# A change to a kernel

A Trainium2 kernel in raw Bass for eight cores. Each change is traced through the code before it is run; then its result is given, and at the end why.

## The inputs

From the reference program:

~~~python
D_MODEL = 2048
BATCH = 4
SEQ = 2048
DEPTH = 1
DEC_BATCH = 128
DEC_SEQ = 1
D_RNN = D_MODEL // 2
RNN_HEADS = 8
RNN_HD = D_RNN // RNN_HEADS
CONV_W = 4
LRU_C = 8.0
D_MLSTM = D_MODEL // 2
MLSTM_HEADS = 4
MLSTM_HD = D_MLSTM // MLSTM_HEADS
CHUNK = 128
N_MEM = 256
X_HEADS = 4
X_HD = D_MODEL // X_HEADS
D_FF = 4 * D_MODEL
EPS = 1e-6
OFF_RX = 0
OFF_RG = OFF_RX + D_RNN
OFF_MU = OFF_RG + D_RNN
OFF_MV = OFF_MU + D_MLSTM
OFF_MO = OFF_MV + D_MLSTM
OFF_MI = OFF_MO + D_MLSTM
OFF_MF = OFF_MI + MLSTM_HEADS
D_IN = OFF_MF + MLSTM_HEADS
def setup_inputs(seed: int = 0) -> dict:
    key = jax.random.key(seed)
    ks = iter(jax.random.split(key, 64))
    def nrm(shape, scale=1.0):
        return jax.random.normal(next(ks), shape, jnp.float32) * scale
    def gain(shape):
        return 1.0 + nrm(shape, 0.01)
    Dp = DEPTH
    lam_a = jax.random.uniform(next(ks), (Dp, D_RNN), jnp.float32, 0.9, 0.999)
    return {
        'x_prompt': nrm((BATCH, SEQ, D_MODEL)),
        'x_sample': nrm((DEC_BATCH, DEC_SEQ, D_MODEL)),
        'mem_prompt': nrm((BATCH, N_MEM, D_MODEL)),
        'state_rglru_h': nrm((Dp, DEC_BATCH, D_RNN), 0.5),
        'state_rglru_conv': nrm((Dp, DEC_BATCH, CONV_W - 1, D_RNN)),
        'state_mlstm_C': nrm((Dp, DEC_BATCH, MLSTM_HEADS, MLSTM_HD, MLSTM_HD), 0.1),
        'state_mlstm_n': nrm((Dp, DEC_BATCH, MLSTM_HEADS, MLSTM_HD), 0.1),
        'state_mlstm_m': nrm((Dp, DEC_BATCH, MLSTM_HEADS)),
        'state_mlstm_conv': nrm((Dp, DEC_BATCH, CONV_W - 1, D_MLSTM)),
        'cache_mem_k': nrm((Dp, DEC_BATCH, N_MEM, X_HEADS, X_HD)),
        'cache_mem_v': nrm((Dp, DEC_BATCH, N_MEM, X_HEADS, X_HD)),
        'g_mix': gain((Dp, D_MODEL)),
        'w_in': nrm((Dp, D_MODEL, D_IN), D_MODEL ** -0.5),
        'conv_rnn_w': nrm((Dp, CONV_W, D_RNN), CONV_W ** -0.5),
        'conv_rnn_b': nrm((Dp, D_RNN), 0.01),
        'lru_wa': nrm((Dp, RNN_HEADS, RNN_HD, RNN_HD), RNN_HD ** -0.5),
        'lru_ba': nrm((Dp, RNN_HEADS, RNN_HD), 0.01),
        'lru_wx': nrm((Dp, RNN_HEADS, RNN_HD, RNN_HD), RNN_HD ** -0.5),
        'lru_bx': nrm((Dp, RNN_HEADS, RNN_HD), 0.01),
        'lru_lambda': jnp.log(lam_a) - jnp.log1p(-lam_a),
        'g_rnn_out': gain((Dp, D_RNN)),
        'conv_ml_w': nrm((Dp, CONV_W, D_MLSTM), CONV_W ** -0.5),
        'conv_ml_b': nrm((Dp, D_MLSTM), 0.01),
        'ml_wq': nrm((Dp, MLSTM_HEADS, MLSTM_HD, MLSTM_HD), MLSTM_HD ** -0.5),
        'ml_wk': nrm((Dp, MLSTM_HEADS, MLSTM_HD, MLSTM_HD), MLSTM_HD ** -0.5),
        'ml_bi': nrm((Dp, MLSTM_HEADS), 0.1),
        'ml_bf': jnp.linspace(3.0, 6.0, MLSTM_HEADS, dtype=jnp.float32)[None, :] + nrm((Dp, MLSTM_HEADS), 0.1),
        'g_ml_out': gain((Dp, MLSTM_HD)),
        'w_out': nrm((Dp, D_MODEL, D_MODEL), D_MODEL ** -0.5),
        'g_xattn': gain((Dp, D_MODEL)),
        'g_mem': gain((Dp, D_MODEL)),
        'w_cq': nrm((Dp, D_MODEL, D_MODEL), D_MODEL ** -0.5),
        'w_mk': nrm((Dp, D_MODEL, D_MODEL), D_MODEL ** -0.5),
        'w_mv': nrm((Dp, D_MODEL, D_MODEL), D_MODEL ** -0.5),
        'w_co': nrm((Dp, D_MODEL, D_MODEL), D_MODEL ** -0.5),
        'g_ffn': gain((Dp, D_MODEL)),
        'w_up': nrm((Dp, D_MODEL, D_FF), D_MODEL ** -0.5),
        'w_down': nrm((Dp, D_FF, D_MODEL), D_FF ** -0.5),
        'g_final': gain((D_MODEL,)),
    }
~~~

## The kernel

This version passes the check below. Parts that the changes do not touch are left out, as marked.

~~~python
import numpy as np
from contextlib import ExitStack
import concourse.bass as bass
import concourse.mybir as mybir
from concourse.bass_utils import run_bass_kernel_spmd
F32 = mybir.dt.float32
BF16 = mybir.dt.bfloat16
AF = mybir.ActivationFunctionType
ALU = mybir.AluOpType
AX = mybir.AxisListType
EPS = 1e-6
NS = 16
TILES = [(0, 512), (512, 512)]
SCL = float(512 ** -0.5)
NT = 1024 + NS
TM = [(0, 347), (347, 347), (694, 346)]
P_GMIX, P_GXA, P_GMEM, P_GFFN, P_GFIN = 0, 16, 32, 48, 64
P_CRW, P_CRB, P_LBA, P_LBX, P_LAM, P_GRN = 80, 112, 120, 128, 136, 144
# ... lines 19 to 22 left out
        self.sem = es.enter_context(nc.semaphore(name))
# ... lines 24 to 27 left out
    def up(self, *mark, by=1):
        self.n += by
        if mark:
            self.note(*mark)
        return by
# ... lines 33 to 35 left out
    def at(self, *mark):
        return self.known[(self.name,) + mark] if self.known else 1
class Plan:
    def __init__(self, nc, at, end):
        self.nc, self.at, self.end = nc, at, end
    def put(self, name, shape, dt, parts=128):
        size = 4 if dt == F32 else 2
        for s in shape:
            size *= s
        t = self.nc.alloc_sbuf_tensor_at(name, [parts] + list(shape), dt, offset=self.at)
        self.at += (size + 63) // 64 * 64
        assert self.at <= self.end, (name, self.at, self.end)
        return t
# ... lines 49 to 54 left out
        before = self.taken.get(b)
# ... lines 56 to 60 left out
    def bank(self, key):
        return self.where[key]
def build_program(known, found):
# ... lines 64 to 112 left out
    with ExitStack() as es:
        def tally(name):
            return Tally(nc, es, name, known, found)
        PE, ACT, DVE, POOL = tally("pe_done"), tally("act_done"), tally("dve_done"), tally("pool_done")
# ... lines 117 to 132 left out
        PS = es.enter_context(nc.psum_tensor("ps", [128, 8, 512], F32))
# ... lines 134 to 142 left out
        prm = pm.put("prm", [NPRM], F32)
# ... lines 144 to 156 left out
        hcar = pm.put("hcar", [8], F32)
# ... lines 158 to 160 left out
        ccol, hcol, hba, hbx = cols[:, 0, :], cols[:, 1, :], cols[:, 2, :], cols[:, 3, :]
# ... lines 162 to 175 left out
        yT = p.put("yT", [16, NT], BF16)
        ssum = p.put("ssum", [NT], F32)
# ... lines 178 to 197 left out
        gel = p.put("gel", [4, 1024], BF16)
        rowqk = Plan(nc, off_gel, off_gel + 8192).put("rowqk", [2, 1024], F32, parts=16)
        off_C = p.at
        xc = [p.put("xc", [1024], F32) for _ in range(2)]
        xcb = p.put("xcb", [1024], BF16)
        rr, ii, mu = [p.put(n, [1024], F32) for n in ("rr", "ii", "mu")]
        off_RM = p.at
# ... lines 205 to 210 stand in the diff
        off_end = p.at
        ndv = Plan(nc, off_ub, off_B).put("ndv", [8, 257], F32)
        p = Plan(nc, off_C, off_RM)
# ... lines 214 to 217 left out
        hjunk = Plan(nc, p.at, off_RM).put("hjunk", [256], F32)
# ... lines 219 to 224 left out
        p = Plan(nc, off_C, off_RM)
# ... lines 226 to 233 left out
        p = Plan(nc, off_C, off_RM)
# ... lines 235 to 346 left out
        aux = Ring([3, 4, 5, 6, 7])
        pacc = Ring([0, 1, 2, 3, 4, 5])
        def tensor_program(e):
# ... lines 350 to 388 left out
                t.then_inc(PE.sem, PE.up(nm, "S", blk))
            def lru_gates(q, cg):
                e.wait_ge(DVE.sem, DVE.at("xcb", q, cg))
                for gi, W in enumerate((lwab, lwxb)):
                    for ti, (t0, n) in enumerate(TILES):
                        b = take(aux, ("ri", q, cg, gi, ti), ACT, "ri", q, cg, gi, ti)
                        e.matmul(PS[:, b, :], W[:, cg, :], xcb[:, t0:t0 + n], start=True, stop=True).then_inc(PE.sem, PE.up("ri", q, cg, gi, ti))
# ... lines 396 to 549 left out
                t.then_inc(PE.sem, PE.up("S", h, i))
# ... lines 551 to 680 left out
            e.wait_ge(DVE.sem, DVE.at("lru", 1, 7))
            for ti, (t0, n) in enumerate(TM):
                b = take(aux, ("rs", ti), ACT, "rs", ti)
                e.matmul(PS[:, b, 0:n], onesf[:, :], ssum[:, t0:t0 + n], start=True, stop=True).then_inc(PE.sem, PE.up("rs", ti))
# ... lines 685 to 851 left out
                            t.then_inc(PE.sem, PE.up("up", g, m, ti))
# ... lines 853 to 868 left out
        def scalar_program(e):
            e.wait_ge(in_const.sem, in_const.at())
            e.activation(ccol, prm[:, P_LAM:P_LAM + 8], AF.Abs).then_inc(ACT.sem, ACT.up())
            e.wait_ge(ACT.sem, ACT.n)
            e.activation(ccol, ccol, AF.Exp, scale=-1.0).then_inc(ACT.sem, ACT.up())
            e.wait_ge(ACT.sem, ACT.n)
            e.activation(ccol, ccol, AF.Ln, bias=1.0).then_inc(ACT.sem, ACT.up("ccol"))
            def x_chunk(q, c):
# ... lines 877 to 882 left out
                else:
                    e.activation(dst[:, c, 0:1024], ring[s][:, :], AF.Copy, scale=prm[:, P_GMIX + c:P_GMIX + c + 1]).then_inc(ACT.sem, ACT.up("xg", q, c))
                    e.wait_ge(ACT.sem, ACT.n)
                e.activation(ring[s][:, :], ring[s][:, :], AF.Square).then_inc(ACT.sem, ACT.up("xsq", q, c))
            def norm_roots(q):
                dst = nrep1 if q else nrep0
                for ti, (t0, n) in enumerate(TM if q else TILES):
                    e.wait_ge(PE.sem, PE.at("nrep", q, ti))
                    e.wait_ge(PE.sem, PE.at("rcol", q))
                    e.activation(dst[:, t0:t0 + n], PS[:, aux.bank(("nrep", q, ti)), 0:n], AF.Sqrt, scale=1.0 / 2048, bias=EPS).then_inc(ACT.sem, ACT.up("nrep", q, ti))
                e.activation(rcol[:, :], PS[:, aux.bank(("rcol", q)), 0:8], AF.Sqrt, scale=1.0 / 2048, bias=EPS).then_inc(ACT.sem, ACT.up("rcol", q))
            def gate_rows(q):
                R_B, R_A, R_e, R_g, R_s = rows1 if q else rows0
                e.wait_ge(DVE.sem, DVE.at("g", q, 2 if q else 1))
                e.activation(R_A[:, :], R_A[:, :], AF.Identity, bias=prm[0:4, P_BI:P_BI + 1]).then_inc(ACT.sem, ACT.up("R_A", q))
                e.activation(R_e[:, :], R_g[:, :], AF.Abs, bias=prm[0:4, P_BF:P_BF + 1]).then_inc(ACT.sem, ACT.up())
                e.wait_ge(ACT.sem, ACT.n)
                e.activation(R_e[:, :], R_e[:, :], AF.Exp, scale=-1.0).then_inc(ACT.sem, ACT.up())
                e.wait_ge(ACT.sem, ACT.n)
                e.activation(R_e[:, :], R_e[:, :], AF.Ln, bias=1.0).then_inc(ACT.sem, ACT.up("lf", q))
            def gate_exps(q):
                R_B, R_A, R_e, R_g, R_s = rows1 if q else rows0
                e.wait_ge(DVE.sem, DVE.at("R_g", q))
                e.activation(R_g[:, :], R_g[:, :], AF.Exp).then_inc(ACT.sem, ACT.up("R_g", q))
                if q:
                    e.wait_ge(DVE.sem, DVE.at("R_w"))
# ... lines 909 to 938 stand in the diff
                lru_a(q, cg)
                lru_mu(q, cg)
            def values(q, blk, ip):
                e.wait_ge(PE.sem, PE.at("v", q, blk, ip))
                e.wait_ge(DVE.sem, DVE.at("rcol", q))
                b = acc.bank(("v", q, blk, ip))
                for i2 in range(2):
                    i = ip * 2 + i2
                    t = e.activation(vtok[:, i, blk % 2, 0:256], PS[:, b, i2 * 256:(i2 + 1) * 256], AF.Copy, scale=rcol[:, i:i + 1])
                t.then_inc(ACT.sem, ACT.up("v", q, blk, ip))
            def out_gate(blk, ip):
                e.wait_ge(PE.sem, PE.at("o", 1, blk, ip))
                b = acc.bank(("o", 1, blk, ip))
                for i2 in range(2):
                    i = ip * 2 + i2
                    t = e.activation(ogt[:, i, blk % 2 * 256:blk % 2 * 256 + 256], PS[:, b, i2 * 256:(i2 + 1) * 256], AF.Sigmoid, scale=rcol[:, i:i + 1])
                t.then_inc(ACT.sem, ACT.up("o", 1, blk, ip))
            def convolution(q, pr):
                for j in range(4):
                    for ti, (t0, n) in enumerate(TILES):
                        e.wait_ge(PE.sem, PE.at("uc", q, pr, j, ti))
# ... lines 960 to 965 stand in the diff
            for c in range(16):
                x_chunk(0, c)
            norm_roots(0)
            gate_rows(0)
            for pr in range(2):
                if pr == 1:
                    e.wait_ge(PE.sem, PE.at("dC", 1, 7))
                for b2 in range(2):
                    blk, cg = pr * 2 + b2, pr * 4 + b2
                    values(0, blk, 0)
                    if b2 == 1:
                        lru_a(0, cg - 1)
                    values(0, blk, 1)
                    if b2 == 1:
                        lru_mu(0, cg - 1)
# ... lines 981 to 985 left out
                    lru_r(0, cg)
                    values(0, blk, 3)
                    lru_i(0, cg)
                lru_a(0, pr * 4 + 1)
                lru_mu(0, pr * 4 + 1)
                x_chunk(1, pr * 8 + 4)
                x_chunk(1, pr * 8 + 5)
                lru_all(0, pr * 4 + 2)
                x_chunk(1, pr * 8 + 6)
                x_chunk(1, pr * 8 + 7)
                lru_all(0, pr * 4 + 3)
# ... lines 997 to 1002 left out
            def queries(h):
                for gi, (dst, scl) in enumerate(((qT, 1.0), (kT, 1.0 / 16))):
                    for oc in range(2):
                        for ti, (t0, n) in enumerate(TILES):
                            e.wait_ge(PE.sem, PE.at("qk", h, gi, oc, ti))
                            e.activation(dst[:, oc, t0:t0 + n], PS[:, aux.bank(("qk", h, gi, oc, ti)), :], AF.Copy, scale=scl).then_inc(ACT.sem, ACT.up("qk", h, gi, oc, ti))
            def chunk(h, i):
                if i % 4 == 0:
# ... lines 1011 to 1015 left out
                    for i4 in range(4):
                        t = e.activation(PS[:, b, i4 * 128:(i4 + 1) * 128], PS[:, b, i4 * 128:(i4 + 1) * 128], AF.Relu, bias=gcols[:, i + i4, 0, h:h + 1])
                    t.then_inc(ACT.sem, ACT.up())
                    e.wait_ge(ACT.sem, ACT.n)
                    e.activation(Eh[:, :], PS[:, b, :], AF.Exp, scale=-1.0).then_inc(ACT.sem, ACT.up("Eh", h, i // 4))
                if i == 0:
# ... lines 1022 to 1024 left out
                    e.activation(Cb[0][:, :, :], C32[:, h, :, :], AF.Copy).then_inc(ACT.sem, ACT.up("Cb", h, 0))
                if i < 7:
# ... lines 1027 to 1029 left out
                    e.activation(Cb[(i + 1) % 2][:, :, :], C32[:, h, :, :], AF.Copy).then_inc(ACT.sem, ACT.up("Cb", h, i + 1))
            def head_squares(h):
                e.wait_ge(DVE.sem, DVE.at("nd", h, 7))
                e.activation(sm8[:, 0:8], ndv[:, :, 256], AF.Abs).then_inc(ACT.sem, ACT.up("abs", h))
                for i in range(8):
                    t = e.activation(hjunk[:, :], ndv[:, i, 0:256], AF.Square, accum_out=sm8[:, 16 + i:17 + i]).then_inc(ACT.sem, ACT.up("hsq", h, i))
# ... lines 1036 to 1039 left out
            def turned(h):
                if h == 2:
                    e.wait_ge(out_bm.sem, out_bm.at())
                for half in range(2):
                    e.wait_ge(PE.sem, PE.at("ytk", h, half))
                    b = aux.bank(("ytk", h, half))
                    for hf in range(2):
                        t = e.activation(yT[:, 8 + h * 2 + hf, half * 512:(half + 1) * 512], psb(b)[:, hf * 512:(hf + 1) * 512], AF.Copy)
                    t.then_inc(ACT.sem, ACT.up("yT", h, half))
            def gelus(blk, j, ti):
# ... lines 1050 to 1055 left out
                e.activation(gel[:, blk % 2 * 2 + j, t0:t0 + n1], gtmp[k % 2][:, 0:n1], AF.Gelu).then_inc(ACT.sem, ACT.up("gel", blk, j, ti))
# ... lines 1057 to 1075 left out
            def mem_squares(half):
                e.wait_ge(DVE.sem, DVE.at("mn", half))
                e.activation(memT[half][:, :, :], memT[half][:, :, :], AF.Square).then_inc(ACT.sem, ACT.up("msq", half))
            def mem_root():
                e.wait_ge(PE.sem, PE.at("msum"))
                e.activation(mrep[:, :], PS[:, aux.bank("msum"), 0:256], AF.Sqrt, scale=1.0 / 2048, bias=EPS).then_inc(ACT.sem, ACT.up("mrep"))
            def mem_values(jb):
# ... lines 1083 to 1086 left out
                for i in range(2):
                    t = e.activation(ost[jb % 4][:, i, :], PS[:, b, i * 256:(i + 1) * 256], AF.Copy, scale=mcol[:, i:i + 1])
                t.then_inc(ACT.sem, ACT.up("mv", jb))
            for pr in range(2):
# ... lines 1091 to 1107 left out
                else:
# ... lines 1109 to 1114 left out
                    lru_r(1, 0)
                    values(1, 2, 3)
                    lru_i(1, 0)
                    values(1, 3, 0)
                    lru_a(1, 0)
                    values(1, 3, 1)
                    lru_mu(1, 0)
                    values(1, 3, 2)
                    lru_out(0)
                    values(1, 3, 3)
                    lru_r(1, 1)
                    lru_i(1, 1)
                    lru_a(1, 1)
                    lru_mu(1, 1)
                    for blk in (2, 3):
                        for ip in range(4):
                            out_gate(blk, ip)
                            if (blk, ip) == (2, 2):
                                lru_out(1)
                    lru_all(1, 2)
                    lru_out(2)
                    lru_all(1, 3)
                    lru_out(3)
                convolution(1, pr)
                if pr == 1:
                    e.wait_ge(DVE.sem, DVE.at("ucS"))
                    e.activation(ucbS[:, :, :], ucS[:, :, :], AF.Silu).then_inc(ACT.sem, ACT.up("ucbS"))
                    for gi, (dst, scl) in enumerate(((qS, 1.0), (kS, 1.0 / 16))):
                        e.wait_ge(PE.sem, PE.at("qkS", gi))
                        e.activation(dst[:, :, :], PS[:, aux.bank(("qkS", gi)), 0:128].rearrange("p (c t) -> p c t", c=8), AF.Copy, scale=scl).then_inc(ACT.sem, ACT.up("qkS", gi))
                    for gi, scl in enumerate((1.0, 1.0 / 16)):
                        for pr2 in range(2):
                            e.wait_ge(PE.sem, PE.at("row", gi, pr2))
                            e.activation(rowqk[:, gi, pr2 * 512:(pr2 + 1) * 512], PS[0:16, aux.bank(("row", gi, pr2)), :], AF.Copy, scale=scl).then_inc(ACT.sem, ACT.up("row", gi, pr2))
# ... lines 1149 to 1154 left out
            lru_all(1, 4)
            e.wait_ge(DVE.sem, DVE.at("ge", 1, 3, 1, 2))
            e.activation(gelS[:, :, :], gelS[:, :, :], AF.Gelu).then_inc(ACT.sem, ACT.up("gelS"))
            e.activation(ogS[:, :, :], ogS[:, :, :], AF.Sigmoid).then_inc(ACT.sem, ACT.up("ogS"))
            e.wait_ge(DVE.sem, DVE.at("zS"))
            e.activation(gS[2][:, :, :], gS[1][:, :, :], AF.Abs).then_inc(ACT.sem, ACT.up())
            e.wait_ge(ACT.sem, ACT.n)
# ... lines 1162 to 1168 stand in the diff
            e.wait_ge(DVE.sem, DVE.at("logaS"))
            e.activation(aS[:, :, :], tS[:, :, :], AF.Exp).then_inc(ACT.sem, ACT.up("aS"))
            e.activation(mS[:, :, :], tS[:, :, :], AF.Exp, scale=2.0).then_inc(ACT.sem, ACT.up("a2S"))
            e.wait_ge(DVE.sem, DVE.at("gates S"))
            e.activation(wi_s[:, :, :], gS[6][:, :, :], AF.Exp).then_inc(ACT.sem, ACT.up())
            e.activation(gi_s[:, :, :], gS[7][:, :, :], AF.Exp).then_inc(ACT.sem, ACT.up())
# ... lines 1175 to 1183 stand in the diff
                e.wait_ge(PE.sem, PE.at("rs", ti))
                e.activation(ssum[:, t0:t0 + n], PS[:, aux.bank(("rs", ti)), 0:n], AF.Sqrt, scale=1.0 / 1024, bias=EPS).then_inc(ACT.sem, ACT.up("rs", ti))
            def squares(of, m):
                if m > 0:
                    e.wait_ge(DVE.sem, DVE.at("nsum", of, m - 1))
                e.activation(sqf[:, :], X[:, m, :], AF.Square).then_inc(ACT.sem, ACT.up("sq", of, m))
            def norm_input(of, gcol, m):
                e.wait_ge(DVE.sem, DVE.at("X", of, m))
                e.activation(hq[:, m, :], X[:, m, :], AF.Copy, scale=prm[:, gcol + m:gcol + m + 1]).then_inc(ACT.sem, ACT.up("hq", of, m))
                squares(of, m)
            def norm_root(of):
                for ti, (t0, n) in enumerate(TM):
                    e.wait_ge(PE.sem, PE.at("n", of, ti))
                    e.activation(nsum[:, t0:t0 + n], PS[:, pacc.bank(("n", of, ti)), 0:n], AF.Sqrt, scale=1.0 / 2048, bias=EPS).then_inc(ACT.sem, ACT.up("n", of, ti))
# ... lines 1198 to 1200 left out
            def prompt_exps(h):
                for pr in range(4):
# ... lines 1203 to 1205 left out
                    elif h > 0:
                        e.wait_ge(DVE.sem, DVE.at("P", h - 1, pr + 2))
                    b = pacc.bank(("sp", h, pr))
                    for i in range(2):
                        t = e.activation(E[pr % 2][:, i, :], PS[:, b, i * 256:(i + 1) * 256], AF.Exp, scale=SCL, bias=smp[:, pr % 2, i:i + 1], accum_out=smp[:, pr % 2, 2 + i:3 + i])
                    t.then_inc(ACT.sem, ACT.up("Ep", h, pr))
            def prompt_turned(h):
                for hf in range(2):
# ... lines 1214 to 1216 left out
                    e.activation(PT[:, :, hf * 512:(hf + 1) * 512], psb(pacc.bank(("tp", h, hf))).rearrange("p (n t) -> p n t", n=2), AF.Copy).then_inc(ACT.sem, ACT.up("PT", h, hf))
            def prompt_out(h):
                for hf in range(2):
                    for dc in (1, 3):
                        e.wait_ge(PE.sem, PE.at("pv", h, hf, dc))
                        e.activation(qc[:, h * 4 + dc, hf * 512:(hf + 1) * 512], PS[:, pacc.bank(("pv", h, hf, dc)), :], AF.Copy).then_inc(ACT.sem, ACT.up("pv", h, hf, dc))
            def sample_exps(h):
                e.wait_ge(DVE.sem, DVE.at("maxs", h))
                e.activation(Es[:, :], PS[0:16, 6, (h % 2) * 256:(h % 2) * 256 + 256], AF.Exp, scale=SCL, bias=sms[0:16, 0:1], accum_out=sms[0:16, 1:2]).then_inc(ACT.sem, ACT.up("Es", h))
            def sample_sums(h):
# ... lines 1227 to 1229 left out
                e.activation(osb[:, :], PS[0:16, 7, :], AF.Copy).then_inc(ACT.sem, ACT.up("osb", h))
                e.wait_ge(PE.sem, PE.at("ot", h))
                e.activation(qc[:, h * 4:h * 4 + 4, 1024:NT], psb(pacc.bank(("ot", h)))[:, 0:64].rearrange("p (c t) -> p c t", c=4), AF.Copy).then_inc(ACT.sem, ACT.up("ot", h))
# ... lines 1233 to 1256 left out
            for g in range(4):
                for m in range(16):
                    for ti, (t0, n) in enumerate(TM):
                        e.wait_ge(DVE.sem, DVE.at("up", g, m, ti))
                        e.activation(hG[:, m, t0:t0 + n], tmp[k % 3][:, 0:n], AF.Square).then_inc(ACT.sem, ACT.up("hG", g, m, ti))
                        ACT.note("hGn", k)
                        k += 1
                    for u in range(2):
# ... lines 1265 to 1269 left out
                        e.activation(tC[u][:, :], kR[tok % 2][:, hv // 2 * 256:hv // 2 * 256 + 256], AF.Copy, scale=gvS[:, hv, tok:tok + 1]).then_inc(ACT.sem, ACT.up("tC", tok, hv))
# ... lines 1271 to 1274 left out
        def vector_program(e):
            def me():
                e.wait_ge(DVE.sem, DVE.n)
# ... lines 1278 to 1282 left out
            e.tensor_scalar(hba, prm[:, P_LBA:P_LBA + 8], 0.5, None, op0=ALU.mult).then_inc(DVE.sem, DVE.up())
            e.tensor_scalar(hbx, prm[:, P_LBX:P_LBX + 8], 0.5, None, op0=ALU.mult).then_inc(DVE.sem, DVE.up())
            e.tensor_scalar(hcol, prm[:, P_LAM:P_LAM + 8], -1.0, 0.0, op0=ALU.mult, op1=ALU.max).then_inc(DVE.sem, DVE.up())
            e.memset(onesf[:, :], 1.0).then_inc(DVE.sem, DVE.up("const"))
            e.wait_ge(ACT.sem, ACT.at("ccol"))
            me()
            e.tensor_tensor(ccol, ccol, hcol, ALU.add).then_inc(DVE.sem, DVE.up())
            me()
            e.tensor_scalar(hcol, ccol, -4.0, None, op0=ALU.mult).then_inc(DVE.sem, DVE.up())
            e.tensor_scalar(ccol, ccol, -8.0, None, op0=ALU.mult).then_inc(DVE.sem, DVE.up("ccol"))
# ... lines 1293 to 1296 left out
            e.tensor_reduce(nrep1[:, 1024:NT], xsq[:, :, :].rearrange("p c t -> p t c"), AX.X, ALU.add).then_inc(DVE.sem, DVE.up())
            def x_sum(q, c):
# ... lines 1299 to 1306 left out
                else:
                    e.wait_ge(DVE.sem, DVE.at("xs", q, c - 1))
                    e.tensor_tensor(dst[:, 0:1024], dst[:, 0:1024], ring[c % len(ring)][:, :], ALU.add).then_inc(DVE.sem, DVE.up("xs", q, c))
# ... lines 1310 to 1339 left out
            def of_ge(blk, j, ti):
# ... lines 1341 to 1347 left out
                if k > 1:
                    e.wait_ge(ACT.sem, ACT.at("gel", blk // 2 * 2 + (k - 2) // 6, (k - 2) % 6 // 3, (k - 2) % 3))
                e.tensor_tensor(gtmp[k % 2][:, 0:n1], PS[:, b, 0:n1], nrep1[:, t0:t0 + n1], ALU.mult).then_inc(DVE.sem, DVE.up("ge", 1, blk, j, ti))
            def of_sample(nm, blk, dst):
                e.wait_ge(PE.sem, PE.at(nm, "S", blk))
                b = acc.bank((nm, "S", blk))
                e.tensor_tensor(dst[:, blk * 2:blk * 2 + 2, :], PS[:, b, 0:32].rearrange("p (j t) -> p j t", j=2), nrep1[:, 1024:NT].unsqueeze(1).to_broadcast([128, 2, NS]), ALU.mult).then_inc(DVE.sem, DVE.up(nm, "S", blk))
            def taps(cg):
                x_c, j = xc[cg % 2], cg % 4
                me()
                e.tensor_scalar(x_c[:, :], xrb[:, j, 1:1025], prm[:, P_CRW + cg:P_CRW + cg + 1], prm[:, P_CRB + cg:P_CRB + cg + 1], op0=ALU.mult, op1=ALU.add).then_inc(DVE.sem, DVE.up())
                for tap in range(1, 4):
                    me()
                    e.scalar_tensor_tensor(x_c[:, :], xrb[:, j, tap + 1:tap + 1025], prm[:, P_CRW + tap * 8 + cg:P_CRW + tap * 8 + cg + 1], x_c[:, :], op0=ALU.mult, op1=ALU.add).then_inc(DVE.sem, DVE.up())
            def cast(q, cg):
                if cg + 8 * q > 0:
                    e.wait_ge(PE.sem, PE.at("ri", *((q, cg - 1) if cg else (0, 7)), 1, 1))
# ... lines 1365 to 1389 stand in the diff
                nrep = nrep1 if q else nrep0
                me()
                for ti, (t0, n) in enumerate(TM if q else TILES):
                    n1 = min(n, 1024 - t0)
# ... lines 1394 to 1400 left out
                if q:
                    me()
                    e.tensor_scalar(zi[:, :], zi[:, :], prm[0:4, P_BI:P_BI + 1], None, op0=ALU.add).then_inc(DVE.sem, DVE.up())
                    e.tensor_scalar(zf[:, :], zf[:, :], prm[0:4, P_BF:P_BF + 1], None, op0=ALU.add).then_inc(DVE.sem, DVE.up())
            def of_gates_end(q):
# ... lines 1406 to 1408 left out
                e.tensor_scalar(R_g[:, :], R_g[:, :], prm[0:4, P_BF:P_BF + 1], 0.0, op0=ALU.add, op1=ALU.min).then_inc(DVE.sem, DVE.up())
# ... lines 1410 to 1421 left out
                if q:
# ... lines 1423 to 1427 left out
                    e.tensor_tensor(R_e[:, :], R_B[:, :], R_M[:, :], ALU.add).then_inc(DVE.sem, DVE.up())
# ... lines 1429 to 1454 left out
            for pr in range(2):
# ... lines 1456 to 1463 left out
                taps(c0)
                cast(0, c0)
                taps(c0 + 1)
                x_sum(1, pr * 8)
                x_sum(1, pr * 8 + 1)
                cast(0, c0 + 1)
                lru(0, c0)
# ... lines 1471 to 1506 left out
            e.memset(ssum[:, 0:1024], 0.0).then_inc(DVE.sem, DVE.up())
# ... lines 1508 to 1514 left out
            def states(h, i):
# ... lines 1516 to 1521 left out
                e.wait_ge(PE.sem, PE.at("S", h, i))
                if n > 1:
                    e.wait_ge(PE.sem, PE.at("num", (n - 2) // 8, (n - 2) % 8))
                e.tensor_tensor(Pb[n % 2][:, :], PS[:, aux.bank(("S", h, i)), 0:128], Eh[:, (i % 4) * 128:(i % 4 + 1) * 128], ALU.mult).then_inc(DVE.sem, DVE.up("Pb", h, i))
# ... lines 1526 to 1528 left out
                for kc in range(2):
                    e.wait_ge(PE.sem, PE.at("dC", kc, h, i))
                    e.scalar_tensor_tensor(C32[:, h, kc, :], C32[:, h, kc, :], gsrep[:, h, i:i + 1], PS[:, aux.bank(("dC", kc, h, i)), 0:257], op0=ALU.mult, op1=ALU.add).then_inc(DVE.sem, DVE.up("C32", kc, h, i))
            def outputs(h, i):
# ... lines 1533 to 1536 left out
                e.scalar_tensor_tensor(ndv[:, i, :], PS[:, aux.bank(("inter", h, i)), 0:257], gcols[:, i, 1, h:h + 1], ndv[:, i, :], op0=ALU.mult, op1=ALU.add).then_inc(DVE.sem, DVE.up("nd", h, i))
            def head_end(h):
# ... lines 1539 to 1549 left out
                e.tensor_scalar(sm8[:, 24:32], sm8[:, 24:32], 1.0 / 256, EPS, op0=ALU.mult, op1=ALU.add).then_inc(DVE.sem, DVE.up("hms", h))
# ... lines 1551 to 1644 left out
            taps(0)
            cast(1, 0)
            taps(1)
            of_sample("v", 2, vS)
            cast(1, 1)
            lru(1, 0)
            taps(2)
            lru_squares(0)
            cast(1, 2)
            of_sample("v", 3, vS)
            lru(1, 1)
            taps(3)
            lru_squares(1)
# ... lines 1658 to 1662 left out
            cast(1, 3)
# ... lines 1664 to 1666 left out
            lru(1, 2)
            of_u(1, 3, 0, 0)
            lru_squares(2)
# ... lines 1670 to 1673 left out
            lru(1, 3)
# ... lines 1675 to 1679 left out
            for tap in range(3):
                e.tensor_tensor(utS[:, :, :], bufM[:, :, tap, :], pbS(P_CMW + tap * 8), ALU.mult).then_inc(DVE.sem, DVE.up())
                me()
                e.tensor_tensor(ucS[:, :, :], ucS[:, :, :], utS[:, :, :], ALU.add).then_inc(DVE.sem, DVE.up())
                me()
            e.tensor_tensor(ucS[:, :, :], ucS[:, :, :], pbS(P_CMB), ALU.add).then_inc(DVE.sem, DVE.up("ucS"))
            lru_squares(3)
# ... lines 1687 to 1693 left out
            taps(4)
            cast(1, 4)
            e.wait_ge(in_ss.sem, in_ss.at())
            e.tensor_tensor(xcS[:, :, :], xrS[:, :, :], pbS(P_CRW + 24), ALU.mult).then_inc(DVE.sem, DVE.up())
            for tap in range(3):
                e.tensor_tensor(tS[:, :, :], srcS[:, :, tap, :], pbS(P_CRW + tap * 8), ALU.mult).then_inc(DVE.sem, DVE.up())
                me()
                e.tensor_tensor(xcS[:, :, :], xcS[:, :, :], tS[:, :, :], ALU.add).then_inc(DVE.sem, DVE.up())
                me()
            e.tensor_tensor(xcS[:, :, :], xcS[:, :, :], pbS(P_CRB), ALU.add).then_inc(DVE.sem, DVE.up())
# ... lines 1704 to 1707 left out
            for gi in range(2):
                t = e.tensor_copy(gS[gi][:, :, :], PS[:, aux.bank("zS"), gi * 64:(gi + 1) * 64].rearrange("p (h t) -> p h t", h=4))
            t.then_inc(DVE.sem, DVE.up("zS"))
# ... lines 1711 to 1718 stand in the diff
            t.then_inc(DVE.sem, DVE.up("riS"))
            e.wait_ge(ACT.sem, ACT.at("lfS"))
            e.tensor_tensor(gS[3][:, :, :], gS[3][:, :, :], gS[2][:, :, :], ALU.subtract).then_inc(DVE.sem, DVE.up())
            me()
            e.tensor_tensor(gS[4][:, :, :], smR[:, :, :], gS[3][:, :, :], ALU.add).then_inc(DVE.sem, DVE.up())
            me()
            e.tensor_tensor(gS[5][:, :, :], gS[4][:, :, :], gS[0][:, :, :], ALU.max).then_inc(DVE.sem, DVE.up("m S"))
            me()
            e.tensor_tensor(gS[6][:, :, :], gS[4][:, :, :], gS[5][:, :, :], ALU.subtract).then_inc(DVE.sem, DVE.up())
            e.tensor_tensor(gS[7][:, :, :], gS[0][:, :, :], gS[5][:, :, :], ALU.subtract).then_inc(DVE.sem, DVE.up("gates S"))
# ... lines 1729 to 1737 stand in the diff
            me()
            e.tensor_tensor(mS[:, :, :], mS[:, :, :], iS[:, :, :], ALU.mult).then_inc(DVE.sem, DVE.up())
            me()
            e.tensor_tensor(hS[:, :, :], hS[:, :, :], mS[:, :, :], ALU.add).then_inc(DVE.sem, DVE.up("hS"))
            me()
            e.wait_ge(ACT.sem, ACT.at("gelS"))
            e.tensor_tensor(tS[:, :, :], hS[:, :, :], gelS[:, :, :], ALU.mult).then_inc(DVE.sem, DVE.up())
            me()
            e.tensor_tensor(yT[:, 0:8, 1024:NT], tS[:, :, :], pbS(P_GRN), ALU.mult).then_inc(DVE.sem, DVE.up())
# ... lines 1747 to 1754 stand in the diff
            me()
            e.tensor_tensor(nS[:, :, :], nS[:, :, :], hN[:, :, :], ALU.add).then_inc(DVE.sem, DVE.up("n S"))
            e.tensor_tensor(c8(gvS), c8(vS), g4(gi_s), ALU.mult).then_inc(DVE.sem, DVE.up("gvS"))
            e.wait_ge(PE.sem, PE.at("qkn"))
            for gi in range(2):
                t = e.tensor_reduce(gS[2 + gi][:, :, :], PS[:, aux.bank("qkn"), gi * 128:(gi + 1) * 128].rearrange("p (h v t) -> p h t v", h=4, v=2), AX.X, ALU.add)
# ... lines 1761 to 1765 left out
            e.tensor_tensor(gS[3][:, :, :], gS[3][:, :, :], gS[9][:, :, :], ALU.add).then_inc(DVE.sem, DVE.up())
            me()
            e.scalar_tensor_tensor(gS[3][:, :, :], gS[3][:, :, :], -1.0, gS[3][:, :, :], op0=ALU.mult, op1=ALU.max).then_inc(DVE.sem, DVE.up())
            me()
# ... lines 1770 to 1779 stand in the diff
            e.tensor_tensor(hN[:, :, :], hN[:, :, :], pS[:, :, :], ALU.add).then_inc(DVE.sem, DVE.up())
            me()
            e.tensor_tensor(c8(hN), c8(hN), g4(gS[4]), ALU.mult).then_inc(DVE.sem, DVE.up())
# ... lines 1783 to 1788 left out
            lru_squares(6)
            lru(1, 7)
            e.wait_ge(PE.sem, PE.at("hsq"))
            e.tensor_reduce(gS[3][:, :, :], PS[:, aux.bank("hsq"), 0:128].rearrange("p (h v t) -> p h t v", h=4, v=2), AX.X, ALU.add).then_inc(DVE.sem, DVE.up("hms"))
            lru_squares(7)
# ... lines 1794 to 1796 left out
            e.tensor_tensor(yT[:, 8:16, 1024:NT].rearrange("p (h v) t -> p h v t", h=4), c8(hN), g4(gS[3]), ALU.mult).then_inc(DVE.sem, DVE.up("yS"))
            for ti, (t0, n) in enumerate(TM):
                e.wait_ge(ACT.sem, ACT.at("rs", ti))
                t = e.reciprocal(ssum[:, t0:t0 + n], ssum[:, t0:t0 + n])
            t.then_inc(DVE.sem, DVE.up("rs"))
            def add_squares(of, m):
# ... lines 1803 to 1806 left out
                else:
                    e.wait_ge(DVE.sem, DVE.at("nsum", of, m - 1))
                    e.tensor_tensor(nsum[:, :], nsum[:, :], sqf[:, :], ALU.add).then_inc(DVE.sem, DVE.up("nsum", of, m))
# ... lines 1810 to 1817 left out
            for m in range(16):
                if m > 0:
                    e.wait_ge(DVE.sem, DVE.at("X", "xa", m - 1))
                for ti, (t0, n) in enumerate(TM):
                    e.wait_ge(PE.sem, PE.at("out", m, ti, 0))
                    e.tensor_tensor(tmp[ti][:, 0:n], PS[:, pacc.bank(("out", m, ti, 0)), 0:n], ssum[:, t0:t0 + n], ALU.mult).then_inc(DVE.sem, DVE.up("out", m, ti, 0))
                for ti, (t0, n) in enumerate(TM):
                    e.wait_ge(PE.sem, PE.at("out", m, ti, 1))
                    e.tensor_tensor(X[:, m, t0:t0 + n], X[:, m, t0:t0 + n], PS[:, pacc.bank(("out", m, ti, 1)), 0:n], ALU.add).then_inc(DVE.sem, DVE.up("out", m, ti, 1))
                for ti, (t0, n) in enumerate(TM):
                    e.wait_ge(DVE.sem, DVE.at("out", m, ti, 1))
                    t = e.tensor_tensor(X[:, m, t0:t0 + n], X[:, m, t0:t0 + n], tmp[ti][:, 0:n], ALU.add).then_inc(DVE.sem, DVE.up())
# ... lines 1830 to 1837 left out
            def cq_block(jb):
                for m in (jb * 2, jb * 2 + 1):
                    h, dc = m // 4, m % 4
                    for ti, (t0, n) in enumerate(TM):
# ... lines 1842 to 1847 left out
                        if ti == 2:
                            if h > 1 and dc == 0:
                                e.wait_ge(PE.sem, PE.at("ks", h - 2, 3))
                            elif m == 0:
# ... lines 1852 to 1931 left out
            for m in range(16):
                for ti, (t0, n) in enumerate(TM):
                    e.wait_ge(PE.sem, PE.at("co", m, ti))
                    e.tensor_tensor(X[:, m, t0:t0 + n], X[:, m, t0:t0 + n], PS[:, pacc.bank(("co", m, ti)), 0:n], ALU.add).then_inc(DVE.sem, DVE.up("co", m, ti))
# ... lines 1936 to 1940 left out
            for g in range(4):
                for m in range(16):
# ... lines 1943 to 1945 left out
                        e.wait_ge(PE.sem, PE.at("up", g, m, ti))
                        if k > 2:
                            e.wait_ge(ACT.sem, ACT.at("hGn", k - 3))
                        e.scalar_tensor_tensor(tmp[k % 3][:, 0:n], PS[:, pacc.bank(("up", g, m, ti)), 0:n], 0.0, nsum[:, t0:t0 + n], op0=ALU.max, op1=ALU.mult).then_inc(DVE.sem, DVE.up("up", g, m, ti))
                        k += 1
                    for u in range(2):
# ... lines 1952 to 1955 left out
                        e.scalar_tensor_tensor(Cu[s2][:, hv, :], Cu[s2][:, hv, :], wi_s[:, hv // 2, tok:tok + 1], tC[u][:, :], op0=ALU.mult, op1=ALU.add).then_inc(DVE.sem, DVE.up("Cu", tok, hv))
                if g < 3:
                    for m in range(16):
                        for ti, (t0, n) in enumerate(TM):
                            e.wait_ge(PE.sem, PE.at("dn", g, m, ti))
                            e.tensor_tensor(X[:, m, t0:t0 + n], X[:, m, t0:t0 + n], PS[:, pacc.bank(("dn", g, m, ti)), 0:n], ALU.add).then_inc(DVE.sem, DVE.up("dn", g, m, ti))
                e.wait_ge(DVE.sem, DVE.n)
            for m in range(16):
                for ti, (t0, n) in enumerate(TM):
                    e.wait_ge(PE.sem, PE.at("dn", 3, m, ti))
                    e.tensor_tensor(X[:, m, t0:t0 + n], X[:, m, t0:t0 + n], PS[:, pacc.bank(("dn", 3, m, ti)), 0:n], ALU.add).then_inc(DVE.sem, DVE.up("dn", 3, m, ti))
# ... lines 1967 to 2016 left out
        def sync_program(e):
# ... lines 2018 to 2098 left out
            e.wait_ge(DVE.sem, DVE.at("lru", 1, 7))
            e.dma_start(out=oph_d, in_=hcar[:, :]).then_inc(out_state.sem, out_state.up(by=16))
# ... lines 2101 to 2136 left out
def taps(x):
    return np.ascontiguousarray(x.reshape(16, 3, 8, 128).transpose(3, 2, 1, 0))
# ... lines 2139 to 2148 left out
    prm = np.zeros((128, NPRM), np.float32)
# ... lines 2150 to 2170 left out
        prm=prm, gmlrep=gmlrep, ident=ident, tri=tri,
# ... lines 2172 to 2243 left out
~~~

## The check

Each version is built for the chip and then run in the instruction-level simulator with its race detector on. The run must end, and the outputs must be finite and agree with the reference within bounds. A version can fail by a data race, a semaphore race, a deadlock, NaN or inf, wrong values, a read of memory that it has not written, or a refusal by the build. The simulator fills memory that was never written with NaN and refuses most reads of bytes that still belong to an earlier tile.

## Change 1, to the kernel above

~~~diff
--- before.py
+++ after.py
@@ -205,6 +205,10 @@
         R_M = p.put("R_M", [1024], F32, parts=4)
         diag0 = Plan(nc, off_RM, p.at).put("diag0", [4, 4, 128], BF16)
         nrep1 = p.put("nrep1", [NT], F32)
+        rr2 = Plan(nc, off_RM, off_RM + 4096).put("rr2", [1024], F32)
+        ii2 = Plan(nc, off_RM + 4096, off_RM + 4096 + 4160).put("ii2", [1024], F32)
+        def lru_pair(q, cg):
+            return (rr2, ii2) if q and cg in (5, 7) else (rr, ii)
         gcols = p.put("gcols", [8, 4, 4], F32)
         gsrep = p.put("gsrep", [4, 8], F32)
         rcol = p.put("rcol", [8], F32)
@@ -909,30 +913,38 @@
                     e.activation(R_e[:, :], R_e[:, :], AF.Exp, scale=-1.0).then_inc(ACT.sem, ACT.up("R_e"))
                     e.activation(R_B[:, :], R_B[:, :], AF.Exp).then_inc(ACT.sem, ACT.up("R_w"))
             def lru_r(q, cg):
-                if cg + 8 * q > 0:
+                if q and cg > 5:
+                    e.wait_ge(DVE.sem, DVE.at("lru", 1, cg - 2))
+                elif cg + 8 * q > 0 and (q, cg) != (1, 5):
                     e.wait_ge(DVE.sem, DVE.at("lru", *((q, cg - 1) if cg else (0, 7))))
+                r_, i_ = lru_pair(q, cg)
                 for ti, (t0, n) in enumerate(TILES):
                     e.wait_ge(PE.sem, PE.at("ri", q, cg, 0, ti))
-                    e.activation(rr[:, t0:t0 + n], PS[:, aux.bank(("ri", q, cg, 0, ti)), :], AF.Tanh, scale=0.5, bias=hba[:, cg:cg + 1]).then_inc(ACT.sem, ACT.up("ri", q, cg, 0, ti))
+                    e.activation(r_[:, t0:t0 + n], PS[:, aux.bank(("ri", q, cg, 0, ti)), :], AF.Tanh, scale=0.5, bias=hba[:, cg:cg + 1]).then_inc(ACT.sem, ACT.up("ri", q, cg, 0, ti))
             def lru_i(q, cg):
+                r_, i_ = lru_pair(q, cg)
                 for ti, (t0, n) in enumerate(TILES):
                     e.wait_ge(PE.sem, PE.at("ri", q, cg, 1, ti))
-                    e.activation(ii[:, t0:t0 + n], PS[:, aux.bank(("ri", q, cg, 1, ti)), :], AF.Tanh, scale=0.5, bias=hbx[:, cg:cg + 1]).then_inc(ACT.sem, ACT.up("ri", q, cg, 1, ti))
+                    e.activation(i_[:, t0:t0 + n], PS[:, aux.bank(("ri", q, cg, 1, ti)), :], AF.Tanh, scale=0.5, bias=hbx[:, cg:cg + 1]).then_inc(ACT.sem, ACT.up("ri", q, cg, 1, ti))
             def lru_a(q, cg):
+                r_, i_ = lru_pair(q, cg)
+                if cg > 0:
+                    e.wait_ge(DVE.sem, DVE.at("scan", q, cg - 1))
                 e.wait_ge(ACT.sem, ACT.at("ri", q, cg, 0, 1))
-                e.activation(mu[:, :], rr[:, :], AF.Exp, scale=ccol[:, cg:cg + 1], bias=ccol[:, cg:cg + 1]).then_inc(ACT.sem, ACT.up("a2", q, cg))
+                e.activation(mu[:, :], r_[:, :], AF.Exp, scale=ccol[:, cg:cg + 1], bias=ccol[:, cg:cg + 1]).then_inc(ACT.sem, ACT.up("a2", q, cg))
                 e.wait_ge(ACT.sem, ACT.n)
-                e.activation(rr[:, :], rr[:, :], AF.Exp, scale=hcol[:, cg:cg + 1], bias=hcol[:, cg:cg + 1]).then_inc(ACT.sem, ACT.up("aa", q, cg))
+                e.activation(r_[:, :], r_[:, :], AF.Exp, scale=hcol[:, cg:cg + 1], bias=hcol[:, cg:cg + 1]).then_inc(ACT.sem, ACT.up("aa", q, cg))
             def lru_mu(q, cg):
                 e.wait_ge(ACT.sem, ACT.at("a2", q, cg))
                 e.activation(mu[:, :], mu[:, :], AF.Sqrt, scale=-0.25, bias=0.25).then_inc(ACT.sem, ACT.up("mu", q, cg))
             def lru_out(cg):
+                r_, i_ = lru_pair(1, cg)
                 e.wait_ge(DVE.sem, DVE.at("hg", cg))
                 if cg == 0:
                     for t in out_mem:
                         e.wait_ge(t.sem, t.at("end"))
-                e.activation(yT[:, cg, 0:1024], ii[:, :], AF.Copy, scale=prm[:, P_GRN + cg:P_GRN + cg + 1]).then_inc(ACT.sem, ACT.up("yr", cg))
-                e.activation(mu[:, :], ii[:, :], AF.Square).then_inc(ACT.sem, ACT.up("hg2", cg))
+                e.activation(yT[:, cg, 0:1024], i_[:, :], AF.Copy, scale=prm[:, P_GRN + cg:P_GRN + cg + 1]).then_inc(ACT.sem, ACT.up("yr", cg))
+                e.activation(r_[:, :], i_[:, :], AF.Square).then_inc(ACT.sem, ACT.up("hg2", cg))
             def lru_all(q, cg):
                 lru_r(q, cg)
                 lru_i(q, cg)
@@ -960,6 +972,8 @@
                         e.activation(uc[:, j, t0:t0 + n], PS[:, aux.bank(("uc", q, pr, j, ti)), :], AF.Silu, bias=prm[:, P_CMB + pr * 4 + j:P_CMB + pr * 4 + j + 1]).then_inc(ACT.sem, ACT.up("uc", q, pr, j, ti))
             def keys_by_tokens(q, h):
                 dst = ktok if q else ktok0
+                if (q, h) == (1, 2):
+                    e.wait_ge(DVE.sem, DVE.at("lru", 1, 3))
                 for ip in range(4):
                     e.wait_ge(PE.sem, PE.at("kt", q, h, ip))
                     e.activation(dst[:, ip * 2:ip * 2 + 2, :], PS[:, aux.bank(("kt", q, h, ip)), :].rearrange("p (i d) -> p i d", i=2), AF.Copy, scale=1.0 / 16).then_inc(ACT.sem, ACT.up("kt", q, h, ip))
@@ -1162,7 +1176,11 @@
             e.activation(gS[2][:, :, :], gS[2][:, :, :], AF.Exp, scale=-1.0).then_inc(ACT.sem, ACT.up())
             e.wait_ge(ACT.sem, ACT.n)
             e.activation(gS[2][:, :, :], gS[2][:, :, :], AF.Ln, bias=1.0).then_inc(ACT.sem, ACT.up("lfS"))
+            lru_r(1, 5)
+            lru_i(1, 5)
             lru_out(4)
+            lru_a(1, 5)
+            lru_mu(1, 5)
             e.wait_ge(DVE.sem, DVE.at("riS"))
             e.activation(rS[:, :, :], rS[:, :, :], AF.Tanh, scale=0.5).then_inc(ACT.sem, ACT.up("rS"))
             e.activation(iS[:, :, :], iS[:, :, :], AF.Tanh, scale=0.5).then_inc(ACT.sem, ACT.up("iS"))
@@ -1175,9 +1193,13 @@
             e.activation(gS[8][:, :, :], gS[5][:, :, :], AF.Exp, scale=-1.0).then_inc(ACT.sem, ACT.up("wi_s"))
             e.wait_ge(ACT.sem, ACT.at("a2S"))
             e.activation(mS[:, :, :], mS[:, :, :], AF.Sqrt, scale=-0.25, bias=0.25).then_inc(ACT.sem, ACT.up("mS"))
-            for cg in range(5, 8):
-                lru_all(1, cg)
+            for cg in range(5, 7):
+                lru_r(1, cg + 1)
+                lru_i(1, cg + 1)
                 lru_out(cg)
+                lru_a(1, cg + 1)
+                lru_mu(1, cg + 1)
+            lru_out(7)
             e.wait_ge(DVE.sem, DVE.at("hms"))
             e.activation(gS[3][:, :, :], gS[3][:, :, :], AF.Sqrt, scale=1.0 / 256, bias=EPS).then_inc(ACT.sem, ACT.up("hrt"))
             for ti, (t0, n) in enumerate(TM):
@@ -1365,25 +1387,27 @@
                 me()
                 e.tensor_copy(xcb[:, :], xc[cg % 2][:, :]).then_inc(DVE.sem, DVE.up("xcb", q, cg))
             def lru(q, cg):
+                r_, i_ = lru_pair(q, cg)
                 e.wait_ge(ACT.sem, ACT.at("ri", q, cg, 1, 1))
-                e.scalar_tensor_tensor(ii[:, :], ii[:, :], 1.0, xc[cg % 2][:, :], op0=ALU.add, op1=ALU.mult).then_inc(DVE.sem, DVE.up())
+                e.scalar_tensor_tensor(i_[:, :], i_[:, :], 1.0, xc[cg % 2][:, :], op0=ALU.add, op1=ALU.mult).then_inc(DVE.sem, DVE.up())
                 e.wait_ge(ACT.sem, ACT.at("mu", q, cg))
                 me()
-                e.tensor_tensor(mu[:, :], mu[:, :], ii[:, :], ALU.mult).then_inc(DVE.sem, DVE.up())
+                e.tensor_tensor(mu[:, :], mu[:, :], i_[:, :], ALU.mult).then_inc(DVE.sem, DVE.up())
                 e.wait_ge(ACT.sem, ACT.at("aa", q, cg))
                 me()
-                e.tensor_tensor_scan(ii[:, :], rr[:, :], mu[:, :], hcar[:, cg:cg + 1], ALU.mult, ALU.add).then_inc(DVE.sem, DVE.up())
-                me()
-                e.tensor_copy(hcar[:, cg:cg + 1], ii[:, 1023:1024]).then_inc(DVE.sem, DVE.up())
+                e.tensor_tensor_scan(i_[:, :], r_[:, :], mu[:, :], hcar[:, cg:cg + 1], ALU.mult, ALU.add).then_inc(DVE.sem, DVE.up("scan", q, cg))
+                me()
+                e.tensor_copy(hcar[:, cg:cg + 1], i_[:, 1023:1024]).then_inc(DVE.sem, DVE.up())
                 if q:
                     me()
-                    e.tensor_tensor(ii[:, :], ii[:, :], gel[:, cg % 4, :], ALU.mult).then_inc(DVE.sem, DVE.up("hg", cg))
+                    e.tensor_tensor(i_[:, :], i_[:, :], gel[:, cg % 4, :], ALU.mult).then_inc(DVE.sem, DVE.up("hg", cg))
                 else:
                     DVE.note("lru", q, cg)
             def lru_squares(cg):
+                r_, i_ = lru_pair(1, cg)
                 e.wait_ge(ACT.sem, ACT.at("hg2", cg))
                 me()
-                e.tensor_tensor(ssum[:, 0:1024], ssum[:, 0:1024], mu[:, :], ALU.add).then_inc(DVE.sem, DVE.up("lru", 1, cg))
+                e.tensor_tensor(ssum[:, 0:1024], ssum[:, 0:1024], r_[:, :], ALU.add).then_inc(DVE.sem, DVE.up("lru", 1, cg))
             def of_gates(q):
                 R_B, R_A, R_e, R_g, R_s = rows1 if q else rows0
                 R_m = R_M if q else rowM0
@@ -1711,8 +1735,8 @@
             me()
             e.tensor_scalar(gS[3][:, :, :], gS[1][:, :, :], 0.0, None, op0=ALU.min).then_inc(DVE.sem, DVE.up())
             taps(5)
+            cast(1, 5)
             lru(1, 4)
-            cast(1, 5)
             e.wait_ge(PE.sem, PE.at("riS"))
             for gi, (dst, col) in enumerate(((rS, P_LBA), (iS, P_LBX))):
                 t = e.tensor_tensor(dst[:, :, :], PS[:, aux.bank("riS"), gi * 128:(gi + 1) * 128].rearrange("p (c t) -> p c t", c=8), pbS(col), ALU.add)
@@ -1729,9 +1753,13 @@
             e.tensor_tensor(jk[:, 0:128].rearrange("p (c t) -> p c t", c=8), qS[:, :, :], kS[:, :, :], ALU.mult).then_inc(DVE.sem, DVE.up())
             e.tensor_tensor(jk[:, 128:256].rearrange("p (c t) -> p c t", c=8), qS[:, :, :], nS[:, :, :], ALU.mult).then_inc(DVE.sem, DVE.up("qkn"))
             taps(6)
+            cast(1, 6)
+            lru_squares(4)
+            lru(1, 5)
             e.wait_ge(ACT.sem, ACT.at("rS"))
             e.scalar_tensor_tensor(tS[:, :, :], rS[:, :, :], 1.0, hcol.unsqueeze(2).to_broadcast([128, 8, NS]), op0=ALU.add, op1=ALU.mult).then_inc(DVE.sem, DVE.up("logaS"))
-            lru_squares(4)
+            taps(7)
+            lru_squares(5)
             e.wait_ge(ACT.sem, ACT.at("mS"))
             e.scalar_tensor_tensor(iS[:, :, :], iS[:, :, :], 1.0, xcS[:, :, :], op0=ALU.add, op1=ALU.mult).then_inc(DVE.sem, DVE.up())
             e.tensor_tensor(hS[:, :, :], aS[:, :, :], h0S[:, :, :], ALU.mult).then_inc(DVE.sem, DVE.up())
@@ -1747,8 +1775,8 @@
             e.tensor_tensor(rS[:, :, :], tS[:, :, :], tS[:, :, :], ALU.mult).then_inc(DVE.sem, DVE.up())
             me()
             e.tensor_reduce(ssum[:, 1024:NT], rS[:, :, :].rearrange("p c t -> p t c"), AX.X, ALU.add).then_inc(DVE.sem, DVE.up("lru S"))
-            lru(1, 5)
-            cast(1, 6)
+            cast(1, 7)
+            lru(1, 6)
             e.wait_ge(ACT.sem, ACT.at("wi_s"))
             e.tensor_tensor(c8(nS), c8(nS), g4(wi_s), ALU.mult).then_inc(DVE.sem, DVE.up())
             e.tensor_tensor(c8(hN), c8(kS), g4(gi_s), ALU.mult).then_inc(DVE.sem, DVE.up())
@@ -1770,10 +1798,6 @@
             e.tensor_tensor(gS[3][:, :, :], gS[3][:, :, :], gS[8][:, :, :], ALU.max).then_inc(DVE.sem, DVE.up())
             me()
             e.reciprocal(gS[4][:, :, :], gS[3][:, :, :]).then_inc(DVE.sem, DVE.up())
-            taps(7)
-            lru_squares(5)
-            lru(1, 6)
-            cast(1, 7)
             e.tensor_tensor(c8(hN), c8(CqT), g4(wi_s), ALU.mult).then_inc(DVE.sem, DVE.up())
             e.tensor_tensor(c8(pS), c8(vS), g4(gS[9]), ALU.mult).then_inc(DVE.sem, DVE.up())
             me()
~~~

### Trace

1. The diff, hunk by hunk.
 - Plan: `rr2` at `off_RM`, 4096 bytes (over `R_M` and `diag0`); `ii2` at `off_RM + 4096` (over `nrep1`); `lru_pair` picks them for q=1, cg 5 and 7.
 - ScalarE helpers: `lru_r` waits change; `lru_a` gains a wait on "scan"; `lru_out` writes the square into `r_`, not `mu`.
 - `keys_by_tokens`: a wait on "lru" (1,3) for (1,2).
 - ScalarE tail: gates of 5 before `lru_out(4)`; gates of cg+1 before `lru_out(cg)`.
 - VectorE `lru`, `lru_squares`: pair buffers, mark "scan", squares read from `r_`.
 - VectorE tail: `cast`, `taps`, `lru`, `lru_squares` of 5 to 7 move earlier.

2. Placement in bytes. `R_M` is [1024] F32, 4096 bytes, a multiple of 64, so `nrep1` begins at `off_RM + 4096`. `nrep1` is 1040 × 4 = 4160 bytes, 65 × 64, so `gcols` begins at +8256. `ii2` takes 4096 of the 4160 and covers columns 0..1023; columns 1024..1039, the sample part, stay intact. `rr2` spans 128 partitions where `R_M` names four, but the slot is reserved on all partitions. The main plan does not grow.

3. Does anyone still read `nrep1[:, 0:1024]` when ii2 is written? The first write is `lru_i(1,5)`, behind `PE.at("ri", 1, 5, 1, ti)`. That matmul waits `DVE.at("xcb", q, cg)`, the increment of `cast(1,5)`. The last printed full-width VectorE reader is `of_ge(3,1,2)`, and ScalarE has already waited `DVE.at("ge", 1, 3, 1, 2)`. `of_sample` reads only `1024:NT`. Closed for the printed readers.

4. Is `R_M` dead at `lru_r(1,5)`? A printed reader is the `R_e` = `R_B + R_M` add, far earlier on VectorE and covered by the wait chain of step 3. Any TensorE reader for the heads lies before `ri(1,5)` if the heads end before that point, and matmuls complete in program order. `diag0` shares that slot already. A DMA or GpSimd reader, or a later-phase load into this span, would be in left-out lines; nothing printed shows one.

5. Does moving the square from `mu` to `r_` clobber a live value? `lru_out(cg)` waits `DVE.at("hg", cg)`. On VectorE, "hg" follows the scan that reads `r_`, with `me()` between. `lru_squares` waits "hg2" and reads the same `r_`. Safe.

6. Is `mu` overwritten too soon, now that `lru_a(1,cg)` can run before the squares of cg-1? The scan of cg-1 is the last reader of `mu`, and `lru_a` waits `DVE.at("scan", q, cg - 1)`, the scan's own increment. At cg = 0, q = 1, `lru_r` waits ("lru", 0, 7), noted after the `hcar` copy, which is later than the scan. At (0,0) there is no earlier user.

7. Is a pair reused before it is free? (1,5) takes rr2/ii2 first. (1,6) takes rr/ii and waits "lru" (1,4), the increment of `lru_squares(4)`, which itself waited "hg2" (4), hence after both ScalarE reads of `ii`. (1,7) waits `lru_squares(5)`. For cg 1 to 4 the old wait on cg-1 stands, and it is exactly the reader of `rr`.

8. Why the `keys_by_tokens` wait? Its plan lies over `off_C`: `xc` 8192 bytes and `xcb` 2048 put `rr` at +10240. The squares of 3 now sit in `rr`, so a `ktok` lying there would be written while `lru_squares(3)` reads. The wait orders that. Could it block? `lru_squares(3)` needs only hg2(3), issued by `lru_out(3)` before the convolution, and it comes just after "ucS", which ScalarE already awaits. No cycle. Whether another head buffer written earlier reaches `rr` is in left-out lines; two [2,1024] bf16 query and key buffers would take 8192 bytes if they come first, short of 10240.

9. Parities of `xc`. `taps(6)` writes xc[0] after `lru(1,4)` read it. `taps(7)` writes xc[1] after `lru(1,5)`, which precedes it. `lru(1,6)` reads xc[0], written by `taps(6)`. `cast(1,7)` reads xc[1] after `taps(7)`. Each `cast` waits for the previous group's last gate matmul before rewriting `xcb`, so `cast(1,5)` ahead of `lru(1,4)` is allowed.

10. Deadlock, first trip. ScalarE after "lfS": gates 5, out 4, a 5, mu 5, then waits "riS". VectorE: `cast(1,5)`, `lru(1,4)`, riS. `lru(1,4)` needs only group-4 values, issued before. Gates 5 need `cast(1,5)`, already issued. No cycle.

11. Middle trip. VectorE: `cast(1,6)`, squares 4 (needs out 4), `lru(1,5)` (needs mu 5, issued before ScalarE's riS wait), logaS, `taps(7)`, squares 5. Squares 5 need out 5, which follows gates 6 on ScalarE. Before that ScalarE waits "logaS" and "gates S", both earlier on VectorE. Gates 6 need `cast(1,6)` and squares 4, also earlier. "mS" precedes them on ScalarE. Closed, if TensorE's left-out order places no wait on a later VectorE mark before gates 6.

12. Last trip. `lru(1,6)` needs a 6 and mu 6, issued before gates 7. Squares 6 need out 6, after gates 7, which need `cast(1,7)` and squares 5, both earlier. `lru(1,7)` and squares 7 follow mu 7 and out 7. Banks: `aux` has five, and a gate group takes four. If "qkn" is taken just before gates 6, gates 7's first matmul wants its bank, freed by the VectorE reduces after `lru(1,6)`; `lru(1,6)` does not need gates 7, so that resolves.

13. The removed block before `c8(hN)` = CqT × wi_s carried many `me()` waits. Does any operand lose its order? The new predecessor is the reciprocal into gS[4], which this op does not touch. `hN`'s earlier readers lie before printed `me()` calls in the gS[3] chain, and so does gS[9], read by that chain. gS[4] is read only after a further `me()`. "wi_s" was awaited earlier. CqT's own wait is not printed; the removed waits on ScalarE and TensorE still occur, only sooner.

14. Same-engine order for the inserted VectorE work: `taps`, `cast` and `lru_squares` each put `me()` before dependent operations. `lru(1,5)` reads xc[1], which `cast(1,5)` already waited for. The added ssum update for group 5 is behind `me()`, and the sample reduce writes ssum columns 1024 onward, disjoint. All operands are 128-partition SBUF.

15. Weighing: the riskiest new access is rr2/ii2 over `R_M` and `nrep1`; the chain xcb(1,5), ri(1,5), `lru_r`/`lru_i` closes it for printed readers. The second risk, the mu reuse, is closed by "scan". What remains is left-out DMA or TensorE order. The forecast is that the version passes.

Verdict before the run: it passes the check (chance of passing: 71 in 100).

### Result

The version passed the check. It also gave the right result on a Trainium2 chip.

## Why change 1 passed

A near version failed with a data race:

~~~text
RaceCondition: Single-core race (core 0)
WRITE(ktok_113) without proper synchronization with prior op READ(rr_99) which is DVE instruction #561, but this WRITE is only synchronized with DVE instructions through #560.
Prior Instruction I-19622 : DVE TensorTensor out=[dt.float32@ssum_80_set:[[1040, 128], [1, 1024]]] in=[dt.float32@ssum_80_set:[[1040, 128], [1, 1024]], dt.float32@rr_99_set:[[1024, 128], [1, 1024]]] op=AluOpType.add  update:S[dve_done]++1
Current Instruction I-17129 : ACT Activation out=[dt.bfloat16@ktok_113_set+1024:[[2048, 128], [1, 512]]] in=[dt.float32@ps_set+3584:[[4096, 128], [1, 512]], 0, 0.0625, 0] func=ActivationFunctionType.Copy  update:S[act_done]++1
~~~

From that version to this one:

~~~diff
--- before.py
+++ after.py
@@ -973,4 +973,6 @@
             def keys_by_tokens(q, h):
                 dst = ktok if q else ktok0
+                if (q, h) == (1, 2):
+                    e.wait_ge(DVE.sem, DVE.at("lru", 1, 3))
                 for ip in range(4):
                     e.wait_ge(PE.sem, PE.at("kt", q, h, ip))
~~~

The easiest place to break was the memory under `rr`. The change makes `lru_out` write its square with `e.activation(r_[:, :], i_[:, :], AF.Square)`, so `lru_squares(3)` now reads `rr`, where it used to read `mu`. The `ktok` bytes overlap `rr`: the message pairs the two names. ScalarE rewrites `ktok` in `keys_by_tokens(1, 2)` from matmul results, and waiting for `PE.at("kt", q, h, ip)` says nothing about that VectorE add.

The near version lacked the two added lines. Its message names exactly this pair: the DVE add into `ssum` reading `rr`, instruction #561, and the ACT Copy with scale 0.0625 into `ktok`, ordered only through #560. The new `e.wait_ge(DVE.sem, DVE.at("lru", 1, 3))` waits for the add's own increment, so it covers #561.

In the kernel before the change the add read `mu`, so this read of `rr` did not exist.

The deciding rule comes from the message and the code: a write over another engine's read needs a wait that covers that read. The reuse of `mu` is covered by `DVE.at("scan", q, cg - 1)` in `lru_a`, and already by the wait on "hg" or "lru" of cg-1 ahead of it on ScalarE.

The trace in hindsight. Step 8 decided it: it names the square in `rr`, the `ktok` write and the wait that orders them. Step 6, the scan wait on `mu`, covers the reuse of `mu`.

The last line of step 1 is loose: on VectorE only `cast` of 5 to 7, `taps(7)`, `lru` of 5 and 6 and `lru_squares` of 4 and 5 move earlier. The byte counts hold: 4096 for `R_M`, 4160 for `nrep1`, `gcols` at +8256, `rr` at 8192 + 2048 = 10240.

Steps 3, 4, 8, 11 and 13 rested on left-out lines: the TensorE order, other readers of `R_M` and `nrep1`, the layout of the head buffers, and the wait on `CqT`. Step 8's two [2,1024] buffers and step 12's place for "qkn" were guesses. The pass settles these doubts for the simulator, and the right result on the chip is a separate run that agrees.

To carry over. When a change moves a temporary result into another buffer, list every later tile placed over that buffer's bytes and check that each writer on another engine stands behind a wait that covers the new last reader.
